# A change to a kernel

A Trainium2 kernel in Tile. Each change is traced through the code before it is run; then its result is given, and at the end why.

## The inputs

From the reference program:

~~~python
D_MODEL = 2048
BATCH = 1
SEQ = 256
DEPTH = 2
GRID_W = 64
CTX_LEN = 256
N_MIXERS = 2
MIXER_S5 = 0
MIXER_POOL = 1
S5_GROUP = 16
S5_GROUPS = D_MODEL // S5_GROUP
S5_STATE = 64
S5_DT_MIN = 0.001
S5_DT_MAX = 0.1
POOL_WINDOWS = (2, 4, 8, 16)
POOL_GROUPS = len(POOL_WINDOWS)
POOL_CH = D_MODEL // POOL_GROUPS
D_FF = ((8 * D_MODEL // 3 + 255) // 256) * 256
N_MOD = 6
RMS_EPS = 1e-6
POS_BASE = 10000.0
N_S5_LAYERS = (DEPTH + 1) // 2
N_POOL_LAYERS = DEPTH // 2
kernel_name = "hybrid_s5_pool_convffn_dit"
_drawn_inputs = setup_inputs
def setup_inputs(seed: int = 0) -> dict:
    key = jax.random.key(seed)
    ks = jax.random.split(key, 24)
    f32 = jnp.float32
    nrm = lambda k, shp: jax.random.normal(k, shp, f32)
    G, P, C = S5_GROUPS, S5_STATE, S5_GROUP
    s5_lam_re = -0.5 + 0.01 * nrm(ks[5], (N_S5_LAYERS, 2, G, P))
    s5_lam_im = math.pi * jnp.arange(P, dtype=f32) + 0.01 * nrm(ks[6], (N_S5_LAYERS, 2, G, P))
    s5_log_step = jax.random.uniform(ks[7], (N_S5_LAYERS, 2, G), f32,
                                     math.log(S5_DT_MIN), math.log(S5_DT_MAX))
    ffn_conv = 0.3 * nrm(ks[18], (DEPTH, 3, 2 * D_FF))
    ffn_conv = ffn_conv.at[:, 1].add(1.0)
    return {
        "x": nrm(ks[0], (BATCH, SEQ, D_MODEL)),
        "c": nrm(ks[1], (BATCH, D_MODEL)),
        "ctx": nrm(ks[2], (BATCH, CTX_LEN, D_MODEL)),
        "c_ctx": nrm(ks[3], (D_MODEL,)),
        "ada_w": 0.5 * D_MODEL ** -0.5 * nrm(ks[4], (DEPTH, D_MODEL, N_MOD * D_MODEL)),
        "ada_b": 0.01 * nrm(ks[8], (DEPTH, N_MOD * D_MODEL)),
        "norm_g": 1.0 + 0.05 * nrm(ks[9], (DEPTH, 4, D_MODEL)),
        "s5_lam_re": s5_lam_re,
        "s5_lam_im": s5_lam_im,
        "s5_log_step": s5_log_step,
        "s5_b_re": (2 * C) ** -0.5 * nrm(ks[10], (N_S5_LAYERS, 2, G, P, C)),
        "s5_b_im": (2 * C) ** -0.5 * nrm(ks[11], (N_S5_LAYERS, 2, G, P, C)),
        "s5_c_re": P ** -0.5 * nrm(ks[12], (N_S5_LAYERS, 2, G, C, P)),
        "s5_c_im": P ** -0.5 * nrm(ks[13], (N_S5_LAYERS, 2, G, C, P)),
        "s5_d": nrm(ks[14], (N_S5_LAYERS, D_MODEL)),
        "s5_glu_w": D_MODEL ** -0.5 * nrm(ks[15], (N_S5_LAYERS, D_MODEL, 2 * D_MODEL)),
        "pool_w": POOL_CH ** -0.5 * nrm(ks[16], (N_POOL_LAYERS, POOL_GROUPS, POOL_CH, POOL_CH)),
        "pool_scale": 1.0 + 0.1 * nrm(ks[17], (N_POOL_LAYERS, D_MODEL)),
        "ffn_up": D_MODEL ** -0.5 * nrm(ks[19], (DEPTH, D_MODEL, 2 * D_FF)),
        "ffn_conv": ffn_conv,
        "ffn_conv_b": 0.01 * nrm(ks[20], (DEPTH, 2 * D_FF)),
        "ffn_down": D_FF ** -0.5 * nrm(ks[21], (DEPTH, D_FF, D_MODEL)),
    }
def setup_inputs(seed=0):
    import zlib
    import numpy as np
    out = dict(_drawn_inputs(seed))
    spreads = {}
    factors = {'ctx': 33.248,
     'c_ctx': 36.995,
     'ada_b': 3.257,
     's5_lam_re': 64.0,
     'ffn_conv_b': 8.0,
     's5_lam_im': 3.144,
     's5_log_step': 4.293,
     's5_b_re': 4.318,
     's5_b_im': 4.399,
     's5_c_re': 4.35,
     's5_c_im': 4.344}
    for name, (base, spread) in spreads.items():
        noise = np.random.default_rng([zlib.crc32(name.encode()), seed]).standard_normal(out[name].shape)
        drawn = base * np.exp(spread * noise) if base else spread * noise
        out[name] = __import__('jax').numpy.asarray(drawn.astype(out[name].dtype))
    for name, factor in factors.items():
        out[name] = (out[name] * factor).astype(out[name].dtype)
    return out
~~~

## The kernel

This version passes the check below. Parts that the changes do not touch are left out, as marked.

~~~python
import concourse.bass as bass
from concourse import mybir
F16 = mybir.dt.float16
F32 = mybir.dt.float32
I32 = mybir.dt.int32
AF = mybir.ActivationFunctionType
OP = mybir.AluOpType
PSUM = bass.MemoryType.PSUM
DRAM = bass.MemoryType.DRAM
P = 128
NT = 16
SEQ = 256
NG = 128
HG = 64
NFF = 44
WS = 128.0
EPS = 1e-6
MAGIC = 12582912.0
C_ID, C_BO, C_ON, C_MK, C_SEL, C_E = 0, 128, 256, 384, 400, 408
C_N = C_E + 1024
Q_AB, Q_NG, Q_CB, Q_PS, Q_D, Q_C = 0, 192, 320, 496, 512, 528
Q_N = Q_C + 32
class Net:
    def __init__(self, tc, A):
        self.tc, self.nc, self.A = tc, tc.nc, A
    def tt(self, out, a, b, op):
        self.nc.vector.tensor_tensor(out=out, in0=a, in1=b, op=op)
    def mul(self, out, a, b):
        self.tt(out, a, b, OP.mult)
    def add(self, out, a, b):
        self.tt(out, a, b, OP.add)
    def sub(self, out, a, b):
        self.tt(out, a, b, OP.subtract)
    def ts(self, out, a, s1, op0, s2=None, op1=None):
        if op1 is None:
            self.nc.vector.tensor_scalar(out, a, s1, None, op0)
        else:
            self.nc.vector.tensor_scalar(out, a, s1, s2, op0, op1)
    def stt(self, out, a, s, b, op0, op1):
        self.nc.vector.scalar_tensor_tensor(out, a, s, b, op0, op1)
    def act(self, out, a, f, scale=1.0, bias=0.0):
        if isinstance(bias, float) and bias == 0.0:
            self.nc.scalar.activation(out, a, f, scale=scale)
        else:
            self.nc.scalar.activation(out, a, f, bias=bias, scale=scale)
    def copy(self, out, a, scale=1.0):
        self.act(out, a, AF.Copy, scale)
    def mm(self, out, l, r, start, stop):
        self.nc.tensor.matmul(out, l, r, start=start, stop=stop)
    def rsqrt(self, y, a, t):
        yi = y.bitcast(I32)
        ti = t.bitcast(I32)
        self.ts(ti, a.bitcast(I32), 1, OP.logical_shift_right)
        self.ts(yi, ti, -1.0, OP.mult, 1597463007.0, OP.add)
        for _ in range(3):
            self.stt(t, y, -0.5, y, OP.mult, OP.mult)
            self.mul(t, t, a)
            self.stt(y, t, 1.5, y, OP.add, OP.mult)
    def exp(self, out, x, t1, t2):
        self.ts(x, x, -87.0, OP.max, 88.0, OP.min)
# ... lines 61 to 64 left out
        yield 1
        self.stt(x, t1, -0.693359375, x, OP.mult, OP.add)
        yield 1
        self.stt(x, t1, 2.12194440e-4, x, OP.mult, OP.add)
        yield 1
        self.ts(out, x, 1.9875691500e-4, OP.mult, 1.3981999507e-3, OP.add)
# ... lines 71 to 79 left out
        yield 1
        self.stt(out, out, 1.0, x, OP.mult, OP.add)
        yield 1
        self.ts(out, out, 1.0, OP.add)
# ... lines 84 to 88 left out
    def sincos(self, sn, cs, x, j, z, u, v):
# ... lines 90 to 93 left out
        for c in (1.5703125, 4.837512969970703125e-4, 7.54978995489188216e-8):
            self.stt(x, j, -c, x, OP.mult, OP.add)
            yield 1
        self.mul(z, x, x)
# ... lines 98 to 119 left out
        yield 1
        self.stt(v, z, -0.5, v, OP.mult, OP.add)
        yield 1
        self.ts(v, v, 1.0, OP.add)
# ... lines 124 to 129 left out
        yield 1
        self.stt(j, x, -2.0, j, OP.mult, OP.add)
        yield 1
        self.ts(z, x, 0.5, OP.mult, -0.25, OP.add)
# ... lines 134 to 137 left out
        yield 1
        self.stt(x, z, -2.0, x, OP.mult, OP.add)
        yield 1
        self.ts(x, x, -2.0, OP.mult, 1.0, OP.add)
        yield 1
        self.ts(z, j, -1.0, OP.mult, 1.0, OP.add)
        yield 1
        self.mul(sn, u, z)
        yield 1
        self.mul(cs, v, z)
        yield 1
        self.mul(v, v, j)
        yield 1
        self.add(sn, sn, v)
        yield 1
        self.mul(u, u, j)
        yield 1
        self.sub(cs, cs, u)
        yield 1
        self.mul(sn, sn, x)
        yield 1
        self.mul(cs, cs, x)
        yield 1
    PART = (
        [(m, c0, 512) for c0 in (0, 512) for m in range(2)]
        + [(m, 1024, 1024) for m in range(2)]
        + [(m, 0, 2048) for m in range(2, 12)]
    )
    def units(self):
        for i, (m, c0, n) in enumerate(self.PART[:9]):
            kn = 2048 // n
            for k in range(0, NT, kn):
                yield i, k, kn
    def feed(self, n=1):
        for _ in range(n):
            if self.todo:
                self.feed1()
    def feed1(self):
        self.finish()
        i, k0, kn = self.todo.pop(0)
        m, c0, n = self.PART[i]
        nq = n // 4
        w = self.st[self.unit % 3]
        self.nc.sync.dma_start(w, self.A["ada"][self.unit])
        w = w.rearrange("p (k n) -> p k n", k=kn)
        self.unit += 1
        if k0 == 0:
            self.gv = self.ps_gv.tile([P, nq], F32, tag="gv", name=f"gv{i}")
        for k in range(kn):
            for q in range(4):
                self.mm(
                    self.gv[32 * q : 32 * q + 32, :],
                    self.cpad[:, k0 + k, :],
                    w[:, k, q * nq : (q + 1) * nq],
                    k0 + k == 0,
                    k0 + k == NT - 1,
                )
        if k0 + kn == NT:
            self.full = i
    def finish(self):
# ... lines 198 to 200 left out
        self.full = None
        m, c0, n = self.PART[i]
        nq = n // 4
        nb = nq // 128
        rows = self.small.tile([P, nq], F32, tag="rows", name=f"rows{i}")
        self.copy(rows, self.gv)
        pc = self.ps_gc(f"gc{i}", nb)
        for b in range(nb):
            self.mm(pc[:, b, :], rows[:, b * 128 : (b + 1) * 128], self.con[:, C_SEL : C_SEL + 8], True, True)
        j0, nj = c0 // 128, n // 128
        ab = self.par[:, Q_AB + m * 16 + j0 : Q_AB + m * 16 + j0 + nj].rearrange("p (q b) -> p q b", q=4)
        pv = self.small.tile([P, 2, 4, nb], F32, tag="pcs", name=f"pcs{i}")
        self.copy(pv, pc.rearrange("p b (r q) -> p r q b", r=2))
        self.nc.gpsimd.tensor_tensor(
            out=self.mod[:, m, :, j0 : j0 + nj].rearrange("p r (q b) -> p r q b", q=4),
            in0=pv,
            in1=ab[:, None].to_broadcast([P, 2, 4, nb]),
            op=OP.add,
        )
    def run(self, dbg=None):
        tc, nc, A = self.tc, self.nc, self.A
        self.unit = 0
        self.full = None
        self.todo = list(self.units())
        with tc.tile_pool(name="const", bufs=1) as cp, tc.manual_schedule():
            self.con = cp.tile([P, C_E], F32, name="con")
            self.par = cp.tile([P, Q_N], F32, name="par")
            self.cpad = cp.tile([P, NT, 32], F32, name="cpad")
            self.mod = cp.tile([P, 12, 2, NT], F32, name="mod")
            self.Z = cp.tile([P, 4096], F32, name="Z")
            self.st = [cp.tile([P, 2048], F32, name=f"st{i}") for i in range(4)]
            self.G = cp.tile([P, 12288], F32, name="G")
            self.X = cp.tile([P, 4096], F32, name="X")
            self.Y = cp.tile([P, 4160], F32, name="Y")
            self.WH = cp.tile([P, 4096], F32, name="WH")
            self.WL = cp.tile([P, 4096], F32, name="WL")
# ... lines 237 to 239 left out
            self.one = cp.tile([P, 1], F32, name="one")
            nc.vector.memset(self.one, 1.0)
            nc.sync.dma_start(self.con, A["con"][:, :C_E])
            nc.sync.dma_start(self.par, A["par"])
            cc = self.par[:, Q_C : Q_C + 32].rearrange("p (k r) -> p k r", r=2)
            sg = cp.tile([P, NT, 2], F32, name="sg")
            self.act(sg, cc, AF.Sigmoid)
            nc.vector.memset(self.cpad, 0.0)
            self.mul(self.cpad[:, :, 0:2], sg, cc)
            self.ident = self.con[:, C_ID : C_ID + 128]
            self.ones = self.con[:, C_ON : C_ON + 128]
            self.s5(dbg)
            if dbg == "s5":
                for h in range(2):
                    nc.sync.dma_start(A["dz"][0][:, 8 * h : 8 * h + 8], self.zh[h])
                    nc.sync.dma_start(A["dz"][1][:, 8 * h : 8 * h + 8], self.zl[h])
                return
            self.main()
    def s5(self, dbg):
        tc, nc, A = self.tc, self.nc, self.A
        con, par = self.con, self.par
        with tc.tile_pool(name="s5c", bufs=1) as cp, tc.tile_pool(name="tb", bufs=2) as tb, tc.tile_pool(
            name="small", bufs=1
        ) as self.small, tc.tile_pool(name="ps_gv", bufs=1, space=PSUM) as self.ps_gv, tc.tile_pool(
            name="s5y", bufs=1, space=PSUM
        ) as pp, tc.tile_pool(name="s5tr", bufs=2, space=PSUM) as ptr, tc.tile_pool(name="dr", bufs=1, space=DRAM) as dr:
            self.ps_gc = lambda nm, nb: pp.tile([P, nb, 8], F32, tag="gc", name=nm)
# ... lines 267 to 269 left out
            Z = [self.Z[:, i * 2048 : (i + 1) * 2048] for i in range(2)]
            U = self.Y.rearrange("p (g k) -> p g k", k=64)
            Bb = self.WH[:, 0:3072].rearrange("p (v x) -> p v x", v=3)
            TA = self.WH[:, 3072:4032].rearrange("p (k v g) -> p k v g", k=5, v=3)
            scr = dr.tile([16, P, 240], F32, name="scr")
            QX = cp.tile([P, 3, 8, HG], F32, name="QX")
            QY = self.st[3][:, 0:1536].rearrange("p (v s g) -> p v s g", v=3, s=8)
            QO = cp.tile([P, 3, 8, HG], F32, name="QO")
            ab = cp.tile([P, 2, NG], F32, name="ab")
            fr = cp.tile([P, 3, NG], F32, name="fr")
            rst = cp.tile([P, 2, 32], F32, name="rst")
            ck = cp.tile([P, 4, HG], F32, name="ck")
            gsc = cp.tile([P, 4, 4], F32, name="gsc")
# ... lines 283 to 288 left out
            esel = e[1][:, 1024:2048].rearrange("p (g x) -> p g x", g=8)
            nc.sync.dma_start(lam, A["lam"])
            nc.sync.dma_start(cx, A["cck"])
            nc.sync.dma_start(xr, A["xck"])
            nc.sync.dma_start(Bb[:, 1:3], A["b"][0])
            nc.gpsimd.dma_start(pos, A["pck"])
            nc.gpsimd.dma_start(esel, A["con"][:, C_E:].rearrange("p (g x) -> p g x", g=8))
            nc.gpsimd.memset(U[:, HG], 0.0)
            def pos_lo(x):
                v = x.rearrange("p g (r j) -> p (g r) j", j=8)
                self.add(v, v, pos[:, 0:256][:, :, None].to_broadcast([P, 256, 8]))
            def pos_hi(x, tab):
                v = x.rearrange("p g (r j) -> p g r j", j=8)
                self.add(v, v, tab.rearrange("p (g x) -> p g x", g=64)[:, :, None, :].to_broadcast([P, 64, 4, 8]))
            def stats(x, v):
                st = ptr.tile([P, 16, 32], F32, tag="tr", name=f"st{v}")
                for h in range(2):
                    sq = e[4 + h].rearrange("p (g k) -> p g k", k=32)
                    self.act(sq, x[:, h * 64 : (h + 1) * 64], AF.Square)
                    for k in range(4):
                        self.mm(st, con[:, C_BO : C_BO + 128], sq[:, k * 16 : (k + 1) * 16], h == 0 and k == 0, h == 1 and k == 3)
                return st
            def stats2(st, v):
                a = self.small.tile([P, 32], F32, name=f"ra{v}")
                t = self.small.tile([P, 32], F32, name=f"rt{v}")
                nc.vector.tensor_reduce(a, st.rearrange("p g k -> p k g"), mybir.AxisListType.X, OP.add)
                self.ts(a, a, EPS, OP.add)
                self.rsqrt(rst[:, v], a, t)
            def rbc(v):
                return rst[:, v][:, None, :].to_broadcast([P, 64, 32])
            def do(*gens):
                gens = list(gens)
                while gens:
                    for g in list(gens):
                        if next(g, 0) == 0:
                            gens.remove(g)
            def all_(*gens):
                for g in gens:
                    yield from g
                    yield 1
# ... lines 329 to 377 left out
            def powers(h, pw):
                t = tb.tile([P, 2, 4, HG], F32, tag="t", name=f"pt{h}")
# ... lines 380 to 396 left out
            def q_b(QB, pw):
                for lo, s in ((0, 7), (64, 0)):
                    nc.gpsimd.memset(QB[lo : lo + 64, 0, s], 0.0)
                    nc.gpsimd.memset(QB[lo : lo + 64, 1:3, s], 1.0)
                self.copy(QB[0:64, :, 0:7], pw[0:64, 1:4, 6::-1])
                self.copy(QB[64:128, :, 1:8], pw[64:128, 1:4, 0:7])
            def q_o(pw):
                self.copy(QO[0:64], pw[0:64, 1:4])
                self.copy(QO[64:128], pw[64:128, 1:4, ::-1])
            def q_a(pw):
                self.copy(TA[:, 0, 0:2], pw[:, 0:2, 7])
                t = self.small.tile([P, 2, HG], F32, name="qat", tag="sc1")
                for k in range(5):
                    if k < 4:
                        re, im = TA[:, k, 0], TA[:, k, 1]
                        self.mul(t[:, 0], re, re)
                        self.mul(t[:, 1], im, im)
                        self.stt(TA[:, k + 1, 1], re, 2.0, im, OP.mult, OP.mult)
                        self.sub(TA[:, k + 1, 0], t[:, 0], t[:, 1])
                    self.ts(TA[:, k, 2], TA[:, k, 1], -1.0, OP.mult)
            def gsc4(q, r, l):
                return q[:, r, :, l : l + 8].rearrange("p s g -> p g s")[:, :, :, None].to_broadcast([P, 8, 8, 16])
            def c_load(h, b):
                t = self.small.tile([P, 2, 8, 16], F32, name=f"cb{h}_{b}", tag="cb", bufs=3)
                nc.gpsimd.dma_start(t, A["c"][h * 8 + b])
                self.cb[h, b] = t
            self.cb = {}
            def b_ops(h, b, QB, Bk, Bt):
# ... lines 425 to 427 left out
                Cz = self.small.tile([P, 4, 2, 2, 32], F32, name=f"Cz{h}_{b}", tag="Cz", bufs=2)
# ... lines 429 to 439 left out
                for r in range(2):
                    ps = ptr.tile([P, 8, 128], F32, tag="tr", name=f"pb{h}_{b}_{r}")
# ... lines 442 to 444 left out
                lg = ptr.tile([P, 2, 512], F32, tag="tr", name=f"lg{h}_{b}")
# ... lines 446 to 457 left out
                L = self.small.tile([P, 15, 16], F32, name=f"L{h}_{b}", tag="L", bufs=2)
                self.copy(L[:, 7:15].rearrange("p s c -> p (s c)"), lg[:, 1, 0:128])
                self.copy(L[:, 0:7].rearrange("p s c -> p (s c)"), lg[:, 0, 0:112])
                dm = self.small.tile([P, 2, 16], F32, name=f"dm{h}_{b}", tag="dm", bufs=2)
# ... lines 462 to 467 left out
            def s_unit(h, b, Bt):
                bt = Bt.rearrange("p (g r x) -> p g r x", g=8, r=2)
                for g in range(0, 8, 4):
                    G = b * 8 + g
                    ps = ptr.tile([P, 4, 2, 128], F32, tag="tr", name=f"pS{h}_{b}_{g}")
# ... lines 473 to 482 left out
            def tree(ga, gb):
                n, st = 16, 2
                ng = gb - ga
                for lev in range(5):
# ... lines 487 to 489 left out
                    A_ = TA[:, lev, 0, ga:gb][:, None, None, :].to_broadcast([P, n, 2, ng])
                    B_ = TA[:, lev, 1:3, ga:gb][:, None].to_broadcast([P, n, 2, ng])
                    t = [tb.tile([P, n, 2, ng], F32, tag="t", name=f"tr{self.nst}_{i}") for i in range(2)]
# ... lines 493 to 500 left out
            def scan(fill, hook):
                A_ = TA[:, 0, 0][:, None, :].to_broadcast([P, 2, HG])
                for k in range(31):
                    H = Sl[:, k]
                    t1 = self.small.tile([P, 2, HG], F32, name=f"sc1_{self.nst}", tag="sc1")
                    t2 = self.small.tile([P, 2, HG], F32, name=f"sc2_{self.nst}", tag="sc2")
# ... lines 507 to 513 left out
            def o_view(b):
                k = b % 3
                return self.G[:, k * 3072 : (k + 1) * 3072].rearrange("p (v g s c) -> p v g s c", v=3, g=8, s=8)
# ... lines 517 to 519 left out
            def c_ops(h, b):
                cb = self.cb.pop((h, b))
                cd = self.small.tile([P, 8, 16], F32, name=f"cd{h}_{b}", tag="cd", bufs=2)
                O = o_view(b)
                l = b * 8
                def k(r):
                    c = cd if r == 0 else cb[:, r - 1]
                    self.mul(O[:, r], c[:, :, None, :].to_broadcast([P, 8, 8, 16]), gsc4(QO, r, l))
# ... lines 528 to 535 left out
            def m_load(h, b):
                d = scr[h * 8 + b : h * 8 + b + 2].rearrange("u (g c) x -> c (u g) x", c=16)
                for s in range(8):
                    nc.scalar.dma_start(Mt[16 * s : 16 * s + 16], d[:, :, (7 - s) * 16 : (7 - s) * 16 + 128])
            def m_turn(h, b):
                ps = ptr.tile([P, 8, 128], F32, tag="tr", name=f"pm{h}_{b}")
                for g in range(8):
                    nc.tensor.transpose(ps[:, g], Mt[:, 8 * (b % 2) + g], self.ident)
                self.copy(Mm[b % 3], ps)
            def hist(b):
                Hs = Hm[b % 2]
                l = b * 8
                self.copy(Hs[0:64, :, 1:3], Sl[0:64, :, :, l : l + 8].rearrange("p k r g -> p g r k"))
                self.copy(Hs[64:128, :, 1:3], Sl[64:128, ::-1, :, l : l + 8].rearrange("p k r g -> p g r k"))
                nc.gpsimd.tensor_tensor(out=Hs[:, :, 0], in0=Hs[:, :, 1], in1=Hs[:, :, 2], op=OP.add)
            def y_unit(b, y):
                O, M, Hs = o_view(b), Mm[b % 3], Hm[b % 2]
                for gg in range(2):
                    g8 = 2 * (b % 4) + gg
                    for kind in (3, 1, 2, 0):
                        for q in range(4):
                            g = gg * 4 + q
                            o = y[32 * q : 32 * q + 32, g8 * 128 : g8 * 128 + 128]
                            if kind == 3:
                                self.mm(o, U[:, b * 8 + g, 32:64], M[:, g], True, False)
                            else:
                                self.mm(o, Hs[:, g, kind], O[:, kind, g].rearrange("p s c -> p (s c)"), False, kind == 0)
            def y_out(J, y):
                q = tb.tile([P, 8, 8, 16], F32, tag="t", name=f"gq{J}")
                z = tb.tile([P, 8, 8, 16], F32, tag="t", name=f"gz{J}")
# ... lines 566 to 574 left out
                ps = ptr.tile([P, 8, 4, 32], F32, tag="tr", name=f"pz{J}")
# ... lines 576 to 582 left out
            def columns(J, es):
                c = slice(4 * J, 4 * J + 4)
                for v in range(2):
                    self.stt(gsc[:, 2 * v], self.mod[:, 1, v, c], 1.0, par[:, Q_NG + 4 * J : Q_NG + 4 * J + 4], OP.add, OP.mult)
                    self.ts(gsc[:, 2 * v + 1], self.mod[:, 0, v, c], 0.0, OP.add)
                pk = ptr.tile([P, 8, 4, 4], F32, tag="tr", name=f"pk{J}")
                for g in range(8):
                    self.mm(pk[:, g], es[:, g], gsc, True, True)
                j = 32 * (J % 2)
                self.copy(ck[:, :, j : j + 32].rearrange("p v (g q) -> p v g q", g=8), pk.rearrange("p g v q -> p v g q"))
            def modulate(b0, b1):
                n = (b1 - b0) * 8
                for v in (0, 1):
                    sl = U[:, b0 * 8 : b1 * 8, 32 * (1 - v) : 32 * (1 - v) + 32]
                    self.mul(sl, sl, ck[:, 2 * v, b0 * 8 : b0 * 8 + n][:, :, None].to_broadcast([P, n, 32]))
                for v in (0, 1):
                    sl = U[:, b0 * 8 : b1 * 8, 32 * (1 - v) : 32 * (1 - v) + 32]
                    self.add(sl, sl, ck[:, 2 * v + 1, b0 * 8 : b0 * 8 + n][:, :, None].to_broadcast([P, n, 32]))
            def scaled(b0, b1):
                s = slice(b0 * 8, b1 * 8)
                self.mul(U[:, s, 32:64], xr[:, s], rst[:, 1][:, None, :].to_broadcast([P, (b1 - b0) * 8, 32]))
                self.mul(U[:, s, 0:32], cx[:, s], rst[:, 0][:, None, :].to_broadcast([P, (b1 - b0) * 8, 32]))
# ... lines 605 to 640 left out
            rx = e[5].rearrange("p (g k) -> p g k", k=32)
            tab = self.st[3][:, 1536:2048]
            nc.sync.dma_start(Bb[:, 1:3], A["b"][1])
            nc.gpsimd.dma_start(rc, A["cck"][:, HG:, :])
            nc.gpsimd.dma_start(rx, A["xck"][:, HG:, :])
            nc.gpsimd.dma_start(tab, A["pck"][:, 256:])
            pw = pview(Z[1])
            def inputs():
                self.mul(U[:, 0:HG, 0:32], rc, rbc(0))
                yield 1
                pos_hi(rx, tab)
                yield 1
                self.mul(rx, rx, rbc(1))
            es2 = tb.tile([P, 8, 128], F32, tag="t", name="es2")
            nc.gpsimd.dma_start(es2, A["con"][:, C_E:].rearrange("p (g x) -> p g x", g=8))
            def hook0(k):
                if k % 3:
                    self.feed(1)
                if k in (27, 30):
                    columns(2 + (k == 30), es2)
                if k == 8:
                    m_turn(0, 0)
                    m_turn(0, 1)
                    m_load(0, 2)
                if k == 28:
                    m_turn(0, 2)
# ... lines 667 to 670 left out
            def readout(h, extra):
# ... lines 672 to 675 left out
                for b in range(8):
                    if b % 4 == 0:
                        y = pp.tile([P, 1024], F32, tag="y", name=f"y{h}_{b}")
# ... lines 679 to 701 left out
            def modulate1(j, lat):
                s, g = slice(32 * j, 32 * j + 32), [P, 32, 32]
                c = lambda v: ck[:, v, s][:, :, None].to_broadcast(g)
                if lat:
                    self.mul(rx[:, s], rx[:, s], c(0))
                    self.add(U[:, s, 32:64], rx[:, s], c(1))
                else:
                    self.mul(U[:, s, 0:32], U[:, s, 0:32], c(2))
                    self.add(U[:, s, 0:32], U[:, s, 0:32], c(3))
            Bk = [e[3], e[2]] * 4
            bm = [e[4], e[0], Z[1], e[5], e[4], Z[1], e[5], e[4]]
            def extra0(b):
                if b == 1:
                    modulate1(0, False)
                if b == 2:
                    modulate1(1, False)
                if b == 5:
                    q_o(pw)
                    q_a(pw)
                    modulate1(0, True)
                if b == 7:
                    b_ops(1, 0, QY, Bk[0], bm[0])
# ... lines 724 to 727 left out
            next(out)
            modulate1(1, True)
            do(out)
            for b in range(1, 8):
# ... lines 732 to 743 left out
            def hook1(k):
                if k % 2:
                    self.feed(1)
                if k == 8:
                    m_turn(1, 0)
                    m_turn(1, 1)
                    m_load(1, 2)
                if k == 28:
                    m_turn(1, 2)
            fill = c_ops(1, 2)
            scan(fill, hook1)
            do(fill)
            do(readout(1, lambda b: None))
            print("units", self.unit)
            self.feed(-self.unit % 16)
            self.finish()
    def main(self):
        tc, nc, A = self.tc, self.nc, self.A
        par, con = self.par, self.con
        with tc.tile_pool(name="m1", bufs=1) as mp, tc.tile_pool(name="tm", bufs=2) as tm, tc.tile_pool(
            name="mps", bufs=6, space=PSUM
        ) as mps, tc.tile_pool(name="mst", bufs=1, space=PSUM) as mst:
            x = self.X.rearrange("p (k t) -> p k t", t=SEQ)
            ym = self.Y[:, 0:4096].rearrange("p (k t) -> p k t", t=SEQ)
            ghi, glo = (self.G[:, i * 5632 : (i + 1) * 5632].bitcast(F16).rearrange("p (k t) -> p k t", t=SEQ) for i in range(2))
            acc = self.G[:, 11264:12288].rearrange("p (v t) -> p v t", v=4)
            ring = [[t[:, i * 1024 : (i + 1) * 1024].bitcast(F16) for t in (self.WH, self.WL)] for i in range(4)]
            gac = mp.tile([P, 2048], F32, name="gac")
            vec = mp.tile([P, 3, NT], F32, name="vec")
            cvs = mp.tile([P, 2, 3, 88], F32, name="cvs")
            pcm = mp.tile([P, 8 * 4 + 8 * 64], F32, name="pcm")
            uh = lambda k: self.zh[k // 8][:, k % 8]
            ul = lambda k: self.zl[k // 8][:, k % 8]
            cvf = cvs.rearrange("p l w t -> p (l w t)")
            nc.gpsimd.dma_start(pcm, A["pcm"])
            nc.gpsimd.dma_start(cvf, A["cv"])
            nc.gpsimd.dma_start(x, A["xcm"])
            self.slot = 0
            def stage():
                self.slot += 1
                return self.st[self.slot % 3]
            def position():
                self.add(
                    x[:, 0:8].rearrange("p i (r c) -> p (i r) c", c=64),
                    x[:, 0:8].rearrange("p i (r c) -> p (i r) c", c=64),
                    pcm[:, 0:32][:, :, None].to_broadcast([P, 32, 64]),
                )
                self.add(
                    x[:, 8:16].rearrange("p i (r c) -> p i r c", c=64),
                    x[:, 8:16].rearrange("p i (r c) -> p i r c", c=64),
                    pcm[:, 32:].rearrange("p (i c) -> p i c", i=8)[:, :, None, :].to_broadcast([P, 8, 4, 64]),
                )
                self.ts(cvf, cvf, 1.0 / WS, OP.mult)
            def gate(l, n, m, s):
                q = Q_NG + (l * 4 + n) * 16
                self.stt(vec[:, 0], self.mod[:, l * 6 + m, 0], s, par[:, q : q + 16], OP.mult, OP.mult)
            def scale(l, n, m):
                q = Q_NG + (l * 4 + n) * 16
                self.stt(vec[:, 1], self.mod[:, l * 6 + m, 0], 1.0, par[:, q : q + 16], OP.add, OP.mult)
            def gemv():
                for i in range(self.unit // 16, 12):
                    for k in range(NT):
                        w = self.st[3]
                        nc.sync.dma_start(w, A["ada"][self.unit])
                        self.unit += 1
                        yield
                        c = self.cpad[:, k, 0:1]
                        if k == 0:
                            self.ts(gac, w, c, OP.mult)
                        else:
                            self.stt(gac, w, c, gac, OP.mult, OP.add)
                        yield
                    ps = mst.tile([P, NT], F32, tag="sm", name=f"gm{i}")
                    for j in range(NT):
                        self.mm(ps[:, j : j + 1], gac[:, j * 128 : j * 128 + 128], self.one, True, True)
                    self.add(self.mod[:, i, 0], ps, par[:, Q_AB + i * 16 : Q_AB + i * 16 + 16])
                    self.have = i
                self.rate = 0.0
                while True:
                    yield
            self.have = self.unit // 16 - 1
            self.credit = 0.0
            self.busy = False
            adv = gemv()
            def need(m):
                while self.have < m:
                    next(adv)
                    self.busy = not self.busy
            def some():
                self.credit += self.rate
                if self.busy or self.credit >= 1.0:
                    if not self.busy:
                        self.credit -= 1.0
                    next(adv)
                    self.busy = not self.busy
            pieces = []
            ready = {}
            self.piece = self.loaded = 0
            def ensure(p):
                while self.loaded <= p and self.loaded < len(pieces):
                    q = self.loaded
                    self.loaded += 1
                    src = pieces[q]
                    n = src.shape[-1]
                    w = stage()
                    nc.sync.dma_start(w[:, :n], src)
                    hi, lo = (t[:, :n] for t in ring[q % 4])
                    self.copy(hi, w[:, :n], WS)
                    self.stt(lo, w[:, :n], WS, hi, OP.mult, OP.subtract)
                    ready[q] = (hi, lo)
            def take():
                self.piece += 1
                return ready.pop(self.piece - 1)
            fins = []
            def step():
                for g in list(fins):
                    if next(g, 0) == 0:
                        fins.remove(g)
            def after():
                some()
                ensure(self.piece + 3)
                step()
            def drain():
                while fins:
                    step()
                ensure(self.piece + 3)
            def prods(ps, hi, lo, vh, vl, first, last):
                self.mm(ps, hi, vh, first, False)
                self.mm(ps, hi, vl, False, False)
                self.mm(ps, lo, vh, False, last)
            def pair(ps, fin):
                for k0 in (0, 8):
                    hi, lo = (t.rearrange("p (k v n) -> p k v n", k=8, v=2) for t in take())
                    for v in range(2):
                        for k in range(8):
                            prods(ps[v], hi[:, k, v], lo[:, k, v], uh(k0 + k), ul(k0 + k), k0 + k == 0, k0 + k == NT - 1)
                    if k0:
                        fins.append(fin)
                    after()
            def sums(i, ps, sq, s):
                self.nq += 1
                q = acc if i == 0 else tm.tile([P, 4, SEQ], F32, tag="q", name=f"q{self.nq}")
                self.act(ym[:, i], ps, AF.Copy, s)
                self.act(q[:, 0], ps, AF.Square, sq)
                if i == 0:
                    x0 = tm.tile([P, SEQ], F32, tag="y", name=f"x0{self.nq}")
                    self.act(x0, x[:, 0], AF.Square)
                if i < NT - 1:
                    self.act(q[:, 3], x[:, i + 1], AF.Square)
                self.act(q[:, 2], ym[:, i], AF.Square)
                yield 1
                self.stt(q[:, 1], ym[:, i], 2.0, x[:, i], OP.mult, OP.mult)
                if i == 0:
                    self.add(acc[:, 3], acc[:, 3], x0)
                elif i < NT - 1:
                    self.add(acc, acc, q)
                else:
                    self.last_q = q
            self.nq = 0
            def rsqrt2(y, a, t):
                self.ts(t.bitcast(I32), a.bitcast(I32), 1, OP.logical_shift_right)
                self.ts(y.bitcast(I32), t.bitcast(I32), -1.0, OP.mult, 1597463007.0, OP.add)
                c = lambda v, i: v[:, i : i + 1]
                for k in (3.0, 12.0, 768.0):
                    for i in range(2):
                        self.ts(c(t, i), c(y, i), c(a, i), OP.mult, c(y, i), OP.mult)
                    for i in range(2):
                        self.stt(c(y, i), c(t, i), -k, c(y, i), OP.add, OP.mult)
            def norms():
                self.nq += 1
                def total(t, n, nm):
                    ps = mst.tile([P, 4, 2], F32, tag="sm", name=f"{nm}{self.nq}")
                    for v in range(n - 1, -1, -1):
                        for hf in range(2):
                            self.mm(ps[:, v, hf : hf + 1], t[:, v, hf * 128 : hf * 128 + 128], self.ones[:, 0:1], True, True)
                    return ps[:, 0:n]
                sm = tm.tile([P, 4, 2], F32, tag="sa", name=f"sa{self.nq}")
                r = tm.tile([P, 2, 2], F32, tag="r", name=f"r{self.nq}")
                w = tm.tile([P, 2, 2], F32, tag="rw", name=f"rw{self.nq}")
                t = tm.tile([P, 2, 2], F32, tag="rt", name=f"rt{self.nq}")
                bc = mst.tile([P, 2, SEQ], F32, tag="bc", name=f"bc{self.nq}")
                dg = tm.tile([P, 2, 2, 128], F32, tag="dg", name=f"dg{self.nq}", bufs=1)
                for g in fins[:-1]:
                    for _ in g:
                        pass
                self.ts(sm, total(acc, 4, "pa"), 0.0, OP.add)
                self.ts(sm[:, 0], sm[:, 0], EPS, OP.add)
                self.ts(sm[:, 3], sm[:, 3], EPS, OP.add)
                drain()
                self.add(sm[:, 0:3], sm[:, 0:3], total(self.last_q, 3, "pq"))
                def spread(v):
                    for hf in range(2):
                        self.ts(dg[:, v, hf], self.ident, w[:, v, hf : hf + 1], OP.mult, -0.25, OP.mult)
                    for hf in range(2):
                        self.mm(bc[:, v, hf * 128 : hf * 128 + 128], self.ones, dg[:, v, hf], True, True)
                c = lambda v, i: v[:, i : i + 1]
                rsqrt2(w[:, 0], sm[:, 0], t[:, 0])
                self.ts(r[:, 0], w[:, 0], -1.0 / 8192.0, OP.mult)
                spread(0)
                for i in range(2):
                    self.ts(c(t[:, 0], i), c(sm[:, 2], i), c(r[:, 0], i), OP.mult, c(sm[:, 1], i), OP.add)
                for i in range(2):
                    self.ts(c(r[:, 1], i), c(t[:, 0], i), c(r[:, 0], i), OP.mult, c(sm[:, 3], i), OP.add)
                rsqrt2(w[:, 1], r[:, 1], t[:, 1])
                spread(1)
                return bc
            def chain(bc, sh):
                parts = [(0, 1), (1, 2)] + [(i, i + 2) for i in range(2, NT, 2)]
                tl = {}
                def op_t(a, b):
                    self.mul(ym[:, a:b], ym[:, a:b], bc[:, 0][:, None, :].to_broadcast([P, b - a, SEQ]))
                def op_x(a, b):
                    self.add(x[:, a:b], x[:, a:b], ym[:, a:b])
                def op_r(a, b):
                    t = tm.tile([P, 2, SEQ], F32, tag="u", name=f"u{self.nq}_{a}", bufs=3)
                    tl[a] = t
                    self.mul(t[:, : b - a], x[:, a:b], bc[:, 1][:, None, :].to_broadcast([P, b - a, SEQ]))
                    for i in range(a, b):
                        self.act(t[:, i - a], t[:, i - a], AF.Identity, vec[:, 1, i : i + 1], sh[:, i : i + 1])
                    self.copy(self.zh[a // 8][:, a % 8 : a % 8 + b - a], t[:, : b - a])
                def op_lo(a, b):
                    s = slice(a % 8, a % 8 + b - a)
                    self.sub(self.zl[a // 8][:, s], tl.pop(a)[:, : b - a], self.zh[a // 8][:, s])
                op_t(*parts[0])
                for s, ab in enumerate(parts):
                    op_x(*ab)
                    if s + 1 < len(parts):
# ... lines 971 to 977 left out
            def glu_fin(i, ps):
                sg = tm.tile([P, SEQ], F32, tag="sg", name=f"sg{i}")
                y = tm.tile([P, SEQ], F32, tag="y", name=f"y{i}")
                self.act(sg, ps[1], AF.Sigmoid, 1.0 / WS)
                self.stt(y, ps[0], 1.0 / WS, sg, OP.mult, OP.mult)
                yield 1
                yield from sums(i, y, 1.0, vec[:, 0, i : i + 1])
            def glu_job(i):
                ps = [mps.tile([P, SEQ], F32, tag="mm", name=f"pg{i}_{v}") for v in range(2)]
                pair(ps, glu_fin(i, ps))
            def up_fin(l, i, pv):
                h = tm.tile([P, 2, SEQ], F32, tag="hc", name=f"hc{l}_{i}")
                sg = tm.tile([P, SEQ], F32, tag="sg", name=f"sf{l}_{i}")
                c = lambda v: v * NFF + i
                cv = lambda k, v: cvs[:, l, k, c(v) : c(v) + 1]
                for v in range(2):
                    self.act(h[:, v], pv[v], AF.Identity, cv(1, v), par[:, Q_CB + l * 88 + c(v) : Q_CB + l * 88 + c(v) + 1])
                for v in range(2):
                    self.stt(h[:, v, 1:SEQ], pv[v][:, 0 : SEQ - 1], cv(0, v), h[:, v, 1:SEQ], OP.mult, OP.add)
                for v in range(2):
                    self.stt(h[:, v, 0 : SEQ - 1], pv[v][:, 1:SEQ], cv(2, v), h[:, v, 0 : SEQ - 1], OP.mult, OP.add)
                yield 1
                self.act(sg, h[:, 1], AF.Sigmoid)
# ... lines 1001 to 1005 left out
            def up_first(l, bc, sh):
# ... lines 1007 to 1009 left out
                pv = [mps.tile([P, SEQ], F32, tag="mm", name=f"pf{l}_{v}") for v in range(4)]
                k = 0
                for done in chain(bc, sh):
                    while k < done:
                        if k % 8 == 0:
                            ws = [[t.rearrange("p (k n) -> p k n", k=8) for t in ready.pop(p0 + k // 4 + i)] for i in range(2)]
                        for i in range(2):
                            hi, lo = ws[i]
                            for v in range(2):
                                w = slice(v * 128, v * 128 + 128)
                                prods(pv[2 * i + v], hi[:, k % 8, w], lo[:, k % 8, w], uh(k), ul(k), k == 0, k == NT - 1)
                        k += 1
                ensure(p0 + 5)
# ... lines 1023 to 1025 left out
            def up_job(l, i):
                ps = [mps.tile([P, SEQ], F32, tag="mm", name=f"pu{l}_{i}_{v}") for v in range(2)]
                pair(ps, up_fin(l, i, ps))
            def down_job(l, j):
                ps = mps.tile([P, SEQ], F32, tag="mm", name=f"pd{l}_{j}")
                for f0 in (0, 16, 32):
# ... lines 1032 to 1035 left out
                    if f0 == 32:
# ... lines 1037 to 1039 left out
                        fins.append(sums(j, ps, 1.0 / WS, vec[:, 0, j : j + 1]))
                        if j == NT - 1:
                            break
                    after()
            def ffn(l, bc, rates):
                self.rate = rates[0]
                up_first(l, bc, self.mod[:, l * 6 + 3, 0])
                for i in range(2, NFF):
                    up_job(l, i)
                self.rate = rates[1]
                for j in range(NT):
                    down_job(l, j)
            def pooling(bc):
# ... lines 1053 to 1056 left out
                nc.scalar.dma_start(band.rearrange("p h g t -> p (h g t)"), A["band"])
                self.mul(vec[:, 2], self.mod[:, 8, 0], par[:, Q_NG + 80 : Q_NG + 96])
                self.mul(vec[:, 2], vec[:, 2], par[:, Q_PS : Q_PS + 16])
                out = chain(bc, self.mod[:, 6, 0])
                done = 0
                def first(g):
                    nonlocal done
                    while done < 4 * g + 4:
                        done = next(out)
                    hi, lo = (t.rearrange("p (k n) -> p k n", k=4) for t in take())
                    vt = vts[g % 3]
                    pv = [mps.tile([P, 512], F32, tag="mm", name=f"pp{g}_{h}") for h in range(2)]
                    for k in range(4):
                        for h in range(2):
                            s = slice(h * 128, h * 128 + 128)
                            a, b = uh(4 * g + k)[:, s], ul(4 * g + k)[:, s]
                            self.mm(pv[h], a, hi[:, k], k == 0, False)
                            self.mm(pv[h], b, hi[:, k], False, False)
                            self.mm(pv[h], a, lo[:, k], False, k == 3)
                    for h in range(2):
                        self.copy(vt[:, h], pv[h], 1.0 / WS)
                def second(g):
                    vt = vts[g % 3]
                    for o in range(4):
                        ps = mps.tile([P, SEQ], F32, tag="mm", name=f"py{g}_{o}")
                        for h in range(2):
                            self.mm(ps, vt[:, h, o * 128 : o * 128 + 128], band[:, h, g], h == 0, h == 1)
                        i = g * 4 + o
                        fins.append(sums(i, ps, par[:, Q_PS + i : Q_PS + i + 1], vec[:, 2, i : i + 1]))
                        if i < NT - 1:
                            step()
                first(0)
                for g in range(1, 4):
                    first(g)
                    second(g - 1)
                ensure(self.piece + 3)
                second(3)
            half = lambda a: [a[:, :2048], a[:, 2048:]]
            def ffn_pieces(l):
                u = A["up"]
                a, b = half(u[l, 0]), half(u[l, 1])
                pieces.extend([a[0], b[0], a[1], b[1]])
                for i in range(2, NFF):
                    pieces.extend(half(u[l, i]))
                for j in range(NT):
                    d = A["down"][l, j]
                    pieces.extend([d[:, 0:2048], d[:, 2048:4096], d[:, 4096:5632]])
            for i in range(NT):
                pieces.extend(half(A["glu"][i]))
            ffn_pieces(0)
            pieces.extend(A["pool"][g] for g in range(4))
            ffn_pieces(1)
            ensure(3)
            need(2)
            position()
            gate(0, 1, 2, 1.0)
            self.rate = 0.8
            for i in range(NT):
                glu_job(i)
            need(4)
            scale(0, 2, 4)
            bc = norms()
            ffn(0, bc, (0.58, 0.8))
            need(7)
            scale(1, 0, 1)
            bc = norms()
            pooling(bc)
            need(10)
            scale(1, 2, 4)
            bc = norms()
            ffn(1, bc, (0.25, 0.25))
            bc = norms()
            for i in range(0, NT, 2):
                self.mul(ym[:, i : i + 2], ym[:, i : i + 2], bc[:, 0][:, None, :].to_broadcast([P, 2, SEQ]))
                self.add(x[:, i : i + 2], x[:, i : i + 2], ym[:, i : i + 2])
                nc.sync.dma_start(A["out"][:, i : i + 2], x[:, i : i + 2])
def prep(inputs):
    import numpy as np
    f = {k: np.asarray(v) for k, v in inputs.items()}
    D = {}
    col = lambda a: np.moveaxis(a.reshape(a.shape[:-1] + (-1, 128)), -1, 0)
    gam = np.arange(128).reshape(4, 4, 8).transpose(0, 2, 1).reshape(128)
    def ck(a):
        return a.reshape(32, 8, 128, 16)[:, :, gam].transpose(1, 3, 2, 0).reshape(128, 128, 32)
    x = f["x"][0]
    D["xck"] = ck(x)
    D["cck"] = ck(f["ctx"][0])
    D["xcm"] = x.reshape(256, 16, 128).transpose(2, 1, 0)
    quarter = 512
    om = (1.0 / (np.float32(10000.0) ** (np.arange(quarter, dtype=np.float32) / np.float32(quarter)))).astype(np.float32)
    def enc(n):
        a = np.arange(n, dtype=np.float32)[:, None] * om[None]
        return np.concatenate([np.sin(a), np.cos(a)], -1).astype(np.float32)
    er, ec = enc(4), enc(64)
    r_ck = np.broadcast_to(er.T.reshape(64, 16, 4)[gam[:64]].transpose(1, 0, 2)[None], (8, 16, 64, 4)).reshape(128, 256)
# ... lines 1152 to 1174 left out
    D["con"] = con
    par = [
        col(f["ada_b"].reshape(12, 2048)).reshape(128, 192),
        col(f["norm_g"].reshape(8, 2048)).reshape(128, 128),
# ... lines 1179 to 1182 left out
    ]
    D["par"] = np.concatenate(par, 1)
    D["cv"] = col(f["ffn_conv"].reshape(6, 11264)).reshape(128, 528)
    dp = lambda a: a[:, gam].transpose(0, 2, 1).reshape(128, 128)
# ... lines 1187 to 1196 left out
    D["cz"] = cz.reshape(16, 128, 4, 2, 2, 32)
    ada = []
    for m, c0, n in Net.PART:
        w = f["ada_w"][m // 6][:, (m % 6) * 2048 + c0 : (m % 6) * 2048 + c0 + n]
        kn = 2048 // n
        ada.append(w.reshape(16 // kn, kn, 128, n).transpose(0, 2, 1, 3).reshape(16 // kn, 128, 2048))
    D["ada"] = np.concatenate(ada)
    D["glu"] = f["s5_glu_w"][0].reshape(16, 128, 2, 16, 128).transpose(3, 1, 0, 2, 4).reshape(16, 128, 4096)
    D["up"] = f["ffn_up"].reshape(2, 16, 128, 2, 44, 128).transpose(0, 4, 2, 1, 3, 5).reshape(2, 44, 128, 4096)
# ... lines 1206 to 1208 left out
def kernel(**inputs):
# ... lines 1210 to 1212 left out
    from concourse.bass_utils import run_bass_kernel_spmd
    nc = bacc.Bacc("TRN2", target_bir_lowering=False, num_devices=1)
    arrays = prep(inputs)
    A = {k: nc.dram_tensor(k, v.shape, mybir.dt.from_np(v.dtype), kind="ExternalInput").ap() for k, v in arrays.items()}
    A["out"] = nc.dram_tensor("out_0_dram", (128, 16, 256), F32, kind="ExternalOutput").ap()
# ... lines 1218 to 1223 left out
~~~

## The check

Each version is built for the chip and then run in the instruction-level simulator with its race detector on. The run must end, and the outputs must be finite and agree with the reference within bounds. A version can fail by a data race, a semaphore race, a deadlock, NaN or inf, wrong values, a read of memory that it has not written, or a refusal by the build. The simulator fills memory that was never written with NaN and refuses most reads of bytes that still belong to an earlier tile. Tile gives a tile its slot at its first write; tiles of one tag take their slots in the order in which the code first writes them, while other ready work may be reordered; a deadlock over slots is found when the kernel is built.

## Change 1, to the kernel above

~~~diff
--- before.py
+++ after.py
@@ -161,7 +161,8 @@
     PART = (
         [(m, c0, 512) for c0 in (0, 512) for m in range(2)]
         + [(m, 1024, 1024) for m in range(2)]
-        + [(m, 0, 2048) for m in range(2, 12)]
+        + [(m, 0, 2048) for m in range(2, 5)]
+        + [(m, c0, 512) for m in range(5, 12) for c0 in range(0, 2048, 512)]
     )
     def units(self):
         for i, (m, c0, n) in enumerate(self.PART[:9]):
@@ -768,7 +769,8 @@
             ghi, glo = (self.G[:, i * 5632 : (i + 1) * 5632].bitcast(F16).rearrange("p (k t) -> p k t", t=SEQ) for i in range(2))
             acc = self.G[:, 11264:12288].rearrange("p (v t) -> p v t", v=4)
             ring = [[t[:, i * 1024 : (i + 1) * 1024].bitcast(F16) for t in (self.WH, self.WL)] for i in range(4)]
-            gac = mp.tile([P, 2048], F32, name="gac")
+            gac = mp.tile([P, 512], F32, name="gac")
+            ring_a = [self.st[3], mp.tile([P, 2048], F32, name="ra")]
             vec = mp.tile([P, 3, NT], F32, name="vec")
             cvs = mp.tile([P, 2, 3, 88], F32, name="cvs")
             pcm = mp.tile([P, 8 * 4 + 8 * 64], F32, name="pcm")
@@ -801,41 +803,47 @@
                 q = Q_NG + (l * 4 + n) * 16
                 self.stt(vec[:, 1], self.mod[:, l * 6 + m, 0], 1.0, par[:, q : q + 16], OP.add, OP.mult)
             def gemv():
-                for i in range(self.unit // 16, 12):
-                    for k in range(NT):
-                        w = self.st[3]
-                        nc.sync.dma_start(w, A["ada"][self.unit])
-                        self.unit += 1
+                base, i0 = self.unit, self.have * 4 + 4
+                todo = [(m, q, k) for m in range(self.have + 1, 12) for q in range(4) for k in range(0, NT, 4)]
+                def load(u):
+                    if u < len(todo):
+                        nc.sync.dma_start(ring_a[u % 2], A["ada"][base + u])
+                load(0)
+                load(1)
+                yield
+                for u, (m, q, k0) in enumerate(todo):
+                    w = ring_a[u % 2].rearrange("p (k n) -> p k n", k=4)
+                    for k in range(4):
+                        if k == 1 and u:
+                            load(u + 1)
+                        c = self.cpad[:, k0 + k, 0:1]
+                        if k0 + k == 0:
+                            self.ts(gac, w[:, k], c, OP.mult)
+                        else:
+                            self.stt(gac, w[:, k], c, gac, OP.mult, OP.add)
                         yield
-                        c = self.cpad[:, k, 0:1]
-                        if k == 0:
-                            self.ts(gac, w, c, OP.mult)
-                        else:
-                            self.stt(gac, w, c, gac, OP.mult, OP.add)
-                        yield
-                    ps = mst.tile([P, NT], F32, tag="sm", name=f"gm{i}")
-                    for j in range(NT):
-                        self.mm(ps[:, j : j + 1], gac[:, j * 128 : j * 128 + 128], self.one, True, True)
-                    self.add(self.mod[:, i, 0], ps, par[:, Q_AB + i * 16 : Q_AB + i * 16 + 16])
-                    self.have = i
+                    if k0 == 12:
+                        if q == 0:
+                            ps = mst.tile([P, NT], F32, tag="sm", name=f"gm{m}")
+                        for j in range(4):
+                            self.mm(ps[:, 4 * q + j : 4 * q + j + 1], gac[:, j * 128 : j * 128 + 128], self.one, True, True)
+                        if q == 3:
+                            self.add(self.mod[:, m, 0], ps, par[:, Q_AB + m * 16 : Q_AB + m * 16 + 16])
+                            self.have = m
                 self.rate = 0.0
                 while True:
                     yield
             self.have = self.unit // 16 - 1
             self.credit = 0.0
-            self.busy = False
             adv = gemv()
             def need(m):
                 while self.have < m:
                     next(adv)
-                    self.busy = not self.busy
             def some():
                 self.credit += self.rate
-                if self.busy or self.credit >= 1.0:
-                    if not self.busy:
-                        self.credit -= 1.0
+                while self.credit >= 1.0:
+                    self.credit -= 1.0
                     next(adv)
-                    self.busy = not self.busy
             pieces = []
             ready = {}
             self.piece = self.loaded = 0
@@ -1110,13 +1118,13 @@
             need(2)
             position()
             gate(0, 1, 2, 1.0)
-            self.rate = 0.8
+            self.rate = 3.2
             for i in range(NT):
                 glu_job(i)
             need(4)
             scale(0, 2, 4)
             bc = norms()
-            ffn(0, bc, (0.58, 0.8))
+            ffn(0, bc, (2.3, 3.2))
             need(7)
             scale(1, 0, 1)
             bc = norms()
@@ -1124,7 +1132,7 @@
             need(10)
             scale(1, 2, 4)
             bc = norms()
-            ffn(1, bc, (0.25, 0.25))
+            ffn(1, bc, (1.0,1.0))
             bc = norms()
             for i in range(0, NT, 2):
                 self.mul(ym[:, i : i + 2], ym[:, i : i + 2], bc[:, 0][:, None, :].to_broadcast([P, 2, SEQ]))
~~~

### Trace

1. Hunks in order.
- `PART`: m 0..4 keep their split, and m 5..11 become four 512-wide entries each. This alters the DRAM layout of `ada`.
- `gac` shrinks to [P,512], and `ring_a` pairs `self.st[3]` with a new [P,2048] tile.
- `gemv` becomes 512-wide steps with two load buffers. Its PSUM tile `ps` (tag "sm") is now created at q == 0 and added at q == 3, with yields between.
- `busy` goes, and `some` becomes a `while` loop.
- Rates become 3.2, (2.3, 3.2) and (1.0, 1.0).

2. `PART` and units. `self.PART[:9]` is still (0..1, 512-wide, four entries), two 1024-wide entries and m = 2, 3, 4. Units are 4·4 + 2·8 + 3·16 = 80, unchanged. In `prep`, m ≥ 5 gives kn = 4: each unit is [128, 4·512], with order m, c0, k. `gemv` iterates m, q, k0 in steps of 4, the same order, and the view "p (k n)" with k=4 matches. The layout agrees provided `gemv` starts at m = 5.

3. Does it start at m = 5? `self.have = self.unit // 16 - 1`, and some feeds lie in left-out lines. Lower bound: `columns(2..3)` in hook0 need parts 4 and 5, so by k=27 at least 32 units were issued, plus one more feed to run `finish`: 33. Then k = 28, 29 add 2 and hook1 adds 15 (odd k below 31): 50. `self.feed(-self.unit % 16)` rounds up to at least 64, so `have` is 3 or 4. At 4 the layout is right. At 3, m = 4 would be read 512-wide from 2048-wide units. The printed lines do not decide this, so both cases are carried on.

4. `ring_a` hazards. `load(0)` and `load(1)` fill both buffers. During u=1 at k=1, `load(2)` overwrites buffer 0, whose last reader was u=0's k=3 multiply, already in program order. At u=0, `and u` suppresses the load. At the last unit `u < len(todo)` stops it. In general `load(u+1)` writes buffer (u+1)%2, last read in unit u−1, and Tile tracks that write-after-read. `stage()` uses `self.st[self.slot % 3]`, never st[3], so there is no other sharer. This closes.

5. Operands. `gac` is SBUF F32, `w[:, k]` is [P,512] F32 and `c` is a [P,1] scalar; all are Vector operands in SBUF. In each `mm`, the stationary operand is `gac[:, j*128:...]`, the moving operand is `self.one` [P,1], and the output column is 4q+j ≤ 15. Each is start+stop, so no open accumulation is cut: the Trainium skill's PSUM page says a `first_mm` clears bits, not data, so earlier columns of the bank survive. `gac` is rewritten at the next q after these matmuls read it, a dependency Tile orders.

6. SBUF growth: gac 8192 → 2048 and +8192, net +2048 bytes. Printed const tiles: 1632+2240+2048+1536+16384+32768+49152+16384+16640+32768+128+32 = 171712. mp: 2048+8192+192+2112+2176 = 14720. Printed tm tags: q 8192, y 2048, u 6144, hc 4096, sg 2048, dg 2048, small ones 256 = 24832. The sum is 211264 against about 212,800 usable. The printed part fits by about 1,500 bytes; left-out lines may add tiles, so this remains a small doubt.

7. PSUM slots. `mps` has bufs=6 with tag "mm", and `mst` has bufs=1 with tags "sm" and "bc": 8 banks, all used. "sm" has one slot, shared by `gm{m}` in `gemv` and by `pa`/`pq` in `norms`. Formerly the matmuls and the add of one `gm` ran inside one `next`, so no other "sm" tile could come between. Can a `norms()` now fall between q == 0 and q == 3?

8. Counting `next(adv)` calls. Call 1 issues the two loads. Each later call issues one 512-wide step, so call n has issued n−1 steps. One m takes 4·16 = 64 steps. The code after a yield runs at the next call: the first matmuls into `gm` come with step 17 of that m, and the add with step 65 (the first step of the next m).

9. During the GLU, `pair` calls `after()` twice per job, so 32 calls to `some()`. Credit is 32·3.2 = 102.4, giving 102 `next` calls and 101 steps.
- Case `have`=4: steps 1..64 are m=5, closed when step 65 issues. Steps 65..128 are m=6. Its q=0 group ends at step 80, so `gm6` gets its slot and first write before step 81. At step 101 q=0 and q=1 have been written, while q=2, q=3 and the add have not.
- `need(4)`: `have` is 5, so the loop does nothing.
- Case `have`=3: m=4 closes at step 65 and m=5 is at step 101−64 = 37, so `gm5` is open in the same way. `need(4)` again does nothing.

10. Does anything between there and the "sm" request advance `adv`? `scale(0, 2, 4)` does not. `norms()` runs the `fins` generators except the last, then `total(acc, 4, "pa")`. Those generators are `glu_fin`/`sums`; the printed parts of `sums` contain no `some()`. `drain` comes after `pa` and calls only `step` and `ensure`. So `pa`'s first matmul is written while `gm6` holds the only "sm" slot.

11. What releases it? `gm6` is freed only after its last accessor, `self.add(self.mod[:, m, 0], ps, ...)`. That add and the q=2, 3 matmuls come from later `next(adv)` calls, after `norms()` returns. The q=2 matmuls lie behind `pa`'s on TensorE, whose matmuls the skill's TensorE page keeps in program order, and `tc.manual_schedule()` is in force. Thus `pa` waits for `gm6`'s release and `gm6`'s release stands behind `pa`: a cycle. A small rounding of the credit (101 or 103 calls) does not leave the open span, which for m=6 runs from step 81 to 128.

12. Remaining places. `some` as a `while` loop is harmless after the last unit, because the generator then yields for ever with rate 0. Later `norms` calls carry the same hazard at other phases. `base` and `have` are read at the first `next`, before anything changes them.

13. Ranking. The slot cycle on tag "sm" at the first `norms()` holds for both possible values of `have`, and appears when the kernel is built. A wrong layout for m = 4 would matter only if `have` is 3 and only at run time, and the space doubt rests on unseen tiles. The forecast is a deadlock over the single "sm" slot.

Verdict before the run: it deadlocks (chance of passing: 4 in 100).

### Result

The version deadlocked.

~~~text
DeadlockException: Deadlock detected!
Tile pa16_6243 (needed by I-6244, InstMatmult from kernel.py::49) is waiting for a slot of tag 'sm' of pool 'mst' (bufs=1); all of that tag's slots are held by gm6_5847.
If the tiles on a line above must be live at the same time, raise bufs= for their tag or give some of them another tag.
  line 1226, in kernel: with tile.TileContext(nc) as tc:
~~~

## Trying a fix

Steps 9 to 11 found it. The waiting `pa16_6243` belongs to `norms()`, the holder `gm6_5847` to `gemv`, and `sm` has bufs=1. The repair must finish each `gm` tile before a yield; adding four columns per q does so without an extra bank, all eight being used.

~~~diff
--- before.py
+++ after.py
@@ -824,10 +824,10 @@
                         yield
                     if k0 == 12:
-                        if q == 0:
-                            ps = mst.tile([P, NT], F32, tag="sm", name=f"gm{m}")
+                        ps = mst.tile([P, 4], F32, tag="sm", name=f"gm{m}_{q}")
                         for j in range(4):
-                            self.mm(ps[:, 4 * q + j : 4 * q + j + 1], gac[:, j * 128 : j * 128 + 128], self.one, True, True)
+                            self.mm(ps[:, j : j + 1], gac[:, j * 128 : j * 128 + 128], self.one, True, True)
+                        b0 = m * 16 + 4 * q
+                        self.add(self.mod[:, m, 0, 4 * q : 4 * q + 4], ps, par[:, Q_AB + b0 : Q_AB + b0 + 4])
                         if q == 3:
-                            self.add(self.mod[:, m, 0], ps, par[:, Q_AB + m * 16 : Q_AB + m * 16 + 16])
                             self.have = m
                 self.rate = 0.0
~~~

Each `gm` tile now gets its four matmuls and its add inside one `next(adv)`, so no `norms()` can find it open at any phase. Blocks 4q to 4q+3 match the 512 columns of q, and `have` still rises only at q == 3. The holder `gm6` fits the case `have` = 4, where the layout is right. The remaining risk is SBUF space, which rests on left-out tiles. Chance of passing: 90 in 100.

The patched version passed the check.

The run confirms that the slot cycle on "sm" is gone and that no second fault stops the check; it was not made on a chip. The patch cures the fault and keeps the finer steps, both load buffers and the new rates. What it gives up is the single add of 16 columns per m, which becomes four adds of 4. The word "must" before the patch is too strong: advancing `adv` before each `norms()` until the open `gm` tile is added would also break the cycle.

## Why change 1 failed

The rule that decides the case comes from Tile and from the message: a tile keeps its slot until its last accessor, so with one slot that accessor must not be coded behind the first write of another tile of the tag if it depends on that write or, as under `tc.manual_schedule()` here, is kept behind it. Before the change, `gemv` made the tile, issued its matmuls and added it between two yields, so no `norms()` could come in between.

On a chip. The build stops while the instructions are being ordered, so no program exists and nothing reaches a chip.

The trace in hindsight. The forecast before the run was right. Steps 7 to 11 decided it, and their counts hold.

Step 4's "there is no other sharer" is false: `QY` and `tab` in `s5` are also views of `self.st[3]`, though `s5` comes before `main`.

Step 12's "with rate 0" is false for the last down phase: after `need(10)`, at least 385 steps plus 84 from the up jobs exceed 448, so `gemv` has run out before `self.rate = rates[1]` sets 1.0 again. The loop stays harmless, because the generator then only yields.

The name `gm6` settles step 3's doubt, which rested on left-out lines: `have` was 4. The pass of the patched version, with the same `gac` and `ring_a`, settles step 6's space doubt.

To carry over. When a generator's work is cut into finer steps, check whether a tile now lives across a `yield`, and whether code that runs between two resumptions first writes another tile of its tag that can get a slot only when the open tile gives up its own. With bufs=1 one such tile is enough if its last accessor depends on that write or, as under `tc.manual_schedule()` here, is kept behind it.
